# A change to a kernel

A Trainium2 kernel in Tile. Each change is traced through the code before it is run; then its result is given, and at the end why.

## The inputs

From the reference program:

~~~python
D_MODEL = 1024
BATCH = 1
SEQ = 1024
DEPTH = 1
EPS = 1e-6
CHUNK = 128
SSD_INNER = D_MODEL
SSD_HEADDIM = 64
SSD_HEADS = SSD_INNER // SSD_HEADDIM
SSD_GROUPS = 2
SSD_STATE = 128
SSD_CONV = 4
SSD_CONV_DIM = SSD_INNER + 2 * SSD_GROUPS * SSD_STATE
LRU_WIDTH = D_MODEL
LRU_BLOCKS = 4
LRU_BLOCK = LRU_WIDTH // LRU_BLOCKS
LRU_CONV = 4
LRU_C = 8.0
RET_HEADS = 4
RET_QK_DIM = D_MODEL // (2 * RET_HEADS)
RET_V_DIM = D_MODEL // RET_HEADS
RET_WIDTH = RET_HEADS * RET_V_DIM
ROPE_BASE = 10000.0
FFN_DIM = 3 * D_MODEL
FFN_CONV = 3
N_BRANCHES = 3
IN_SPLITS = (SSD_INNER, SSD_CONV_DIM, SSD_HEADS, LRU_WIDTH, LRU_WIDTH,
             RET_HEADS * RET_QK_DIM, RET_HEADS * RET_QK_DIM, RET_WIDTH, RET_WIDTH,
             N_BRANCHES * D_MODEL)
IN_PROJ_DIM = sum(IN_SPLITS)
kernel_name = 'hybrid_ssd_rglru_retention_gated_block'
~~~

The reference program's inputs, by name, type and shape:

~~~text
x: float32 [1, 1024, 1024]
norm_mix: float32 [1, 1024]
w_in: float32 [1, 1024, 10768]
ssd_conv_w: float32 [1, 4, 1536]
ssd_conv_b: float32 [1, 1536]
ssd_dt_bias: float32 [1, 16]
ssd_a_log: float32 [1, 16]
ssd_d: float32 [1, 16]
ssd_norm: float32 [1, 1024]
lru_conv_w: float32 [1, 4, 1024]
lru_conv_b: float32 [1, 1024]
lru_w_a: float32 [1, 4, 256, 256]
lru_b_a: float32 [1, 1024]
lru_w_i: float32 [1, 4, 256, 256]
lru_b_i: float32 [1, 1024]
lru_lambda: float32 [1, 1024]
w_branch: float32 [1, 3, 1024, 1024]
w_o: float32 [1, 1024, 1024]
norm_ffn: float32 [1, 1024]
ffn_w_in: float32 [1, 1024, 6144]
ffn_conv_w: float32 [1, 3, 3072]
ffn_conv_b: float32 [1, 3072]
ffn_w_out: float32 [1, 3072, 1024]
norm_final: float32 [1024]
~~~

## The kernel

This version passes the check below. Parts that the changes do not touch are left out, as marked.

~~~python
import heapq
import numpy as np
import concourse.bass as bass
import concourse.tile as tile
from concourse import mybir
F32 = mybir.dt.float32
F32R = mybir.dt.float32r
AF = mybir.ActivationFunctionType
ALU = mybir.AluOpType
PSUM = bass.MemoryType.PSUM
DRAM = bass.MemoryType.DRAM
P = 128
T = 1024
D = 1024
KT = D // P
H = 512
NF = 24
EPS = 1e-6
W = H + 4
O = 4
SLOTS = {
    "E": 8,
    "C": 12,
    "L": 4,
    "K": 2,
    "AH": 6, "AL": 6,
# ... lines 27 to 44 left out
class Plan:
# ... lines 46 to 48 left out
    def buf(self, name, tag, shape=(P, W), dt=F32):
        return Buf(name, tag, shape, dt)
    def op(self, engs, fn, r=(), w=(), prio=0.0, table=None):
        o = Op()
        o.engs, o.fn, o.prio, o.table = engs, fn, prio, table
# ... lines 54 to 83 left out
    def schedule(self, slots):
# ... lines 85 to 99 left out
        done = []
# ... lines 101 to 118 left out
        while events:
# ... lines 120 to 138 left out
            for e in engines:
# ... lines 140 to 188 left out
                dur = o.engs[e]
# ... lines 190 to 203 left out
        return sorted(ops, key=lambda o: (o.start, o.idx))
def fap(ap, n):
    return ap
class K:
# ... lines 208 to 210 left out
        self.now = 0.0
        self.nconv = 0
    def act(self, out, in_, func=AF.Copy, r=(), w=(), n=H, prio=None, scale=None, bias=None):
        kw = {}
        dur = 0.093 + 0.000833 * n
        def fn(e):
            kw = {}
            if scale is not None:
                kw["scale"] = scale() if callable(scale) else scale
# ... lines 220 to 226 stand in the diff
        engs = {"DVE": d}
        if pool and not any(b.tag in PSUMS for b in list(r) + list(w)):
            engs["POOL"] = 0.15 + 0.0021 * n
        return self.pl.op(engs, fn, r, w, self.now if prio is None else prio)
    def gps(self, fn, r, w, n=H, prio=None):
        return self.pl.op({"POOL": 0.15 + 0.0021 * n}, fn, r, w, self.now if prio is None else prio)
    def pe(self, fn, dur, r, w, prio=None):
        return self.pl.op({"PE": dur}, fn, r, w, self.now if prio is None else prio)
    def dma(self, out, in_, r, w, kb=256, prio=None):
        self.pl.op({"DMA": max(0.46, kb / 360.0)}, lambda e: e.dma_start(out(), in_()), r, w,
                   self.now if prio is None else prio)
    def E(self, name, tag="E"):
        return self.pl.buf(name, tag)
    def R(self, name, tag, n=H):
        return self.pl.buf(name, tag, (P, n), F32R)
    def PS(self, name, tag="pc"):
        return self.pl.buf(name, tag, (P, H))
    def dram(self, name):
        b = self.pl.buf(name, None)
        b.t = self.dpool.tile([P, H], F32, name=name)
        return b
    def store(self, d, src, prio=None):
        self.dma(lambda: d.t, lambda: src.t[:, O:], [src], [d], prio=prio)
    def load(self, name, tag, d, prio=None):
        b = self.E(name, tag)
        self.dma(lambda: b.t[:, O:], lambda: d.t, [d], [b], prio=prio)
        return b
    def load_in(self, name, tag, ap, prio=None):
        b = self.E(name, tag)
        n = 1
        for s in ap.shape[1:]:
            n *= s
# ... lines 259 to 265 stand in the diff
        lead, step = self.SETS[name][1:3]
        def get(p, half, t, pr, again=False):
            key = p + 4 * half, t
            if not callable(raws):
                return raws[key[0]][t]
            if again or key not in raw:
                raw[key] = raws(*key, pr)
            return raw[key]
        def split(key, p, b, pr):
# ... lines 275 to 286 left out
        for m, key in enumerate(self.OPS):
            for n, p in enumerate(order):
                pr = t - lead + step * m + 0.6 * n
                x = lambda half, tok, again=False: get(p, half, tok, pr - self.RAW, again)
                if key == "T1":
                    t1 = sub(key, p, x(0, 1), x(0, 0), pr)
                    a, b = x(0, 0), x(1, 1)
                    self.vec(lambda e, a=a, b=b, t1=t1: e.tensor_tensor(
                        a.t[:, O:], b.t[:, O:], t1.t, ALU.subtract), [b, t1], [a], prio=pr)
                elif key == "T2":
                    split(key, p, x(0, 0), pr)
                elif key == "T3":
                    sub(key, p, x(1, 1), x(0, 1), pr)
                elif key == "T4":
                    sub(key, p, x(1, 0, True), x(0, 0), pr)
# ... lines 302 to 311 stand in the diff
            q.raw, q.sums, q.A, q.ps, q.e, q.done = {}, {}, {}, {}, {}, set()
        def load(q, t, strips):
            for s in strips:
                b = q.k.pl.buf(f"wr{s}_{q.name}{len(q.done)}", "WR", (P, KT * P))
                q.k.dma(lambda b=b: b.t, lambda s=s: q.src[:, s * KT * P : (s + 1) * KT * P], [], [b], kb=512,
                        prio=t - q.k.STRIP + 0.1 * s)
                q.raw[s] = b
            q.sums, q.A = {}, {}
        def block(q, key):
            b, h = q.raw[int(key[1]) - 1], int(key[2]) - 1
            return b, (lambda: b.t[:, h * H : (h + 1) * H])
        SUMS = {"S1": ("A21", "A22", ALU.add), "S2": ("S1", "A11", ALU.subtract),
                "S3": ("A11", "A21", ALU.subtract), "S4": ("A12", "S2", ALU.subtract)}
        def operand(q, key, t):
            if key[0] == "A":
                return q.block(key)
            if key not in q.sums:
# ... lines 329 to 336 left out
                q.k.vec(lambda e: e.tensor_tensor(s.t, aap(), bap(), op), [a, b], [s], prio=t - 1.0)
                q.sums[key] = (s, lambda: s.t)
            return q.sums[key]
        def prep(q, prods, t, step):
            for n, j in enumerate(prods):
                key = q.k.PROD[j][0]
                pr = t + n * step - q.k.PREP
                b, ap = q.operand(key, pr)
                h = q.k.R(f"{q.name}{key}h", "AH")
                l = q.k.R(f"{q.name}{key}l", "AL")
                q.k.act(lambda h=h: h.t, ap, r=[b], w=[h], prio=pr)
# ... lines 348 to 361 stand in the diff
                ps = q.ps[bank]
                ah, al = q.A[j]
                for m, p in enumerate(q.order):
                    bh, bl = q.bset[bop, p]
                    def fn(e, m=m, p=p, bh=bh, bl=bl, ah=ah, al=al, ps=ps, start=start):
                        c = slice(p * P, (p + 1) * P)
                        kw = dict(skip_group_check=True)
# ... lines 369 to 396 stand in the diff
        mid = [j for j in self.ALL if j not in first and j not in late]
        prog = [(q, first, (0,)) for q in qs[:early]]
        prog += [(q, mid, (0, 1)) for q in qs[:early]]
        prog += [(q, [j for j in self.ALL if j not in late], (0, 1)) for q in qs[early:]]
        prog += [(q, late, (0, 1)) for q in qs if late]
        t = self.now
        for q, prods, strips in prog:
            step = paces[qs.index(q)] / 7
            q.load(t, strips)
            q.prep(prods, t, step)
            q.run(prods, t, step)
            t += step * len(prods)
        self.now = t
    def out_buf(self, name, buf, ap, ps, func=AF.Copy, tag="E"):
        o = self.E(f"o_{name}", tag) if ps else buf
        if ps or func != AF.Copy:
            self.act(lambda: o.t[:, O:], ap, func, r=[buf], w=[o])
        return o
    def use_func(self, dst, func=AF.Copy):
        def use(s, half, buf, ap, ps):
            d = dst(s, half)
            self.store(d, self.out_buf(d.name, buf, ap, ps, func))
        return use
    def conv(self, raw, halo, w, b, taps, name):
        cv = self.E(f"cv_{name}")
        if halo is None:
            self.vec(lambda e: e.memset(raw.t[:, O - 3 : O], 0.0), [], [raw], n=3, pool=True)
        else:
            self.vec(lambda e: e.tensor_copy(raw.t[:, O - 3 : O], halo()), [self.halo], [raw], n=3)
        self.act(lambda: cv.t[:, O:], lambda: raw.t[:, O:], AF.Identity, r=[raw], w=[cv],
                 scale=lambda: w(taps - 1), bias=b)
# ... lines 428 to 434 stand in the diff
        def use(s, half, buf, ap, ps):
            ch = chan(s)
            d = dst(s, half)
            raw = self.out_buf(d.name, buf, ap, ps)
            h0 = nq % 4 * 8 + s * 4
            hs = slice(h0, h0 + 3)
            cv = self.conv(raw, (lambda: self.halo.t[:, hs]) if half else None,
                           lambda k: w(ch, k), lambda: b(ch), taps, d.name)
            if not half:
                self.vec(lambda e: e.tensor_copy(self.halo.t[:, hs], raw.t[:, W - 3 :]), [raw], [self.halo], n=3)
            if func is not None:
                self.act(lambda: cv.t[:, O:], lambda: cv.t[:, O:], func, r=[cv], w=[cv])
            self.store(d, cv)
        return use
    def rstd(self, acc, n, name):
        ps = self.PS(f"ss_{name}")
        self.pe(lambda e: e.matmul(ps.t, self.c["ones"], acc.t[:, O:], start=True, stop=True), 0.86,
                [acc], [ps])
        self.act(lambda: acc.t[:, O:], lambda: ps.t, AF.Ln, r=[ps], w=[acc], scale=1.0 / n,
                 bias=lambda: self.c["eps"])
        self.act(lambda: acc.t[:, O:], lambda: acc.t[:, O:], AF.Exp, r=[acc], w=[acc], scale=-0.5)
    def sum_sq(self, ps, sqs, first, last):
        def fn(e):
            for n, sq in enumerate(sqs):
                for s in range(4):
                    e.matmul(ps.t[:, s : s + 1], sq.t[:, O + s * P : O + (s + 1) * P], self.c["ones"][:, :1],
                             start=first and n == 0 and s == 0, stop=last and n == len(sqs) - 1, skip_group_check=True)
        self.pe(fn, 0.86 * len(sqs), sqs, [ps])
    def rstd_ps(self, ps, n, tmp):
        r = lambda: tmp.t[:, O : O + 4]
        self.act(r, lambda: ps.t[:, :4], AF.Sqrt, r=[ps], w=[tmp], n=4, scale=1.0 / n,
                 bias=lambda: self.c["eps"])
        self.vec(lambda e: e.reciprocal(r(), r()), [tmp], [tmp], dur=0.1)
        self.pe(lambda e: [e.matmul(ps.t[:, s * P : (s + 1) * P], tmp.t[:, O + s, None].to_broadcast([P, P]),
                                    self.c["ident"], start=True, stop=True) for s in range(4)], 0.87, [tmp], [ps])
        return ps
    def add_sq(self, acc, b, name, tag="L", tmp=None, pool=True):
        if acc.writer is None:
            self.act(lambda: acc.t[:, O:], lambda: b.t[:, O:], AF.Square, r=[b], w=[acc])
        else:
            sq = tmp or self.E(f"sq_{name}", tag)
            self.act(lambda: sq.t[:, O:], lambda: b.t[:, O:], AF.Square, r=[b], w=[sq])
            self.vec(lambda e: e.tensor_tensor(acc.t[:, O:], acc.t[:, O:], sq.t[:, O:], ALU.add),
                     [acc, sq], [acc], pool=pool)
# ... lines 479 to 485 stand in the diff
        op = 0.07 + 0.00105 * n
        def absx(e_):
            e, s, s2 = tmp()
            v.scalar_tensor_tensor(e, x(), -1.0, x(), ALU.mult, ALU.max)
        def head(e_):
            e, s, s2 = tmp()
            v.tensor_scalar(s, e, 2.0, None, ALU.add)
            v.reciprocal(s, s)
            v.tensor_tensor(s, s, e, ALU.mult)
            v.tensor_tensor(s2, s, s, ALU.mult)
            v.tensor_scalar(e, s2, 1.0 / 19, None, ALU.mult)
        def steps(ds):
            def fn(e_):
# ... lines 499 to 502 left out
        def tail(e_):
# ... lines 504 to 541 left out
        self.Bdt = self.fixed("dt_", None)
        self.Bcc = self.fixed("cc_", None)
        self.Bcar = self.fixed("car_", None)
    def fixed(self, name, t):
        b = self.pl.buf(name, None)
# ... lines 547 to 549 left out
    def start(self):
        pl, c = self.pl, self.c
        x = [[None, None] for _ in range(KT)]
        acc = [self.E(f"acc_mix{t}", "K") for t in range(2)]
        self.now = -100.0
        wdt = pl.buf("wdt", "L", (P, KT * 16))
        self.dma(lambda: wdt.t, lambda: self.i["w_dt"], [], [wdt], kb=64)
# ... lines 557 to 562 stand in the diff
            for k in range(KT):
                self.now = self.START[0] + self.START[1] * t + 0.7 * k
                x[k][t] = self.load_in(f"x{k}_{t}", "C" if k % 4 < 3 else "E",
                                       self.i["xT"][k][:, t * H : (t + 1) * H])
                self.add_sq(acc[t], x[k][t], f"x{k}_{t}")
                self.pe(lambda e, k=k, t=t, pdt=pdt: e.matmul(
                    pdt.t[:16, :], wdt.t[:, k * 16 : k * 16 + 16], x[k][t].t[:, O:],
                    start=(k == 0), stop=(k == KT - 1)), 1.7 if 4 * t + k < 3 else 0.86, [wdt, x[k][t]], [pdt])
            ps = self.PS(f"ss_mix{t}")
            self.now = -100.0 + self.START[2] * t
            self.sum_sq(ps, [acc[t]], True, True)
# ... lines 574 to 583 left out
        self.now = self.TDT
# ... lines 585 to 590 left out
        tmp = self.E("sp_tmp", "L")
# ... lines 592 to 597 left out
        ch = lambda ap: ap.rearrange("p (c h) -> p c h", h=16)
# ... lines 599 to 622 left out
        pr = self.PS("ps_acs")
        self.pe(lambda e: [e.transpose(pr.t[:, s * P : (s + 1) * P], tm.t[:, s * P : (s + 1) * P].bitcast(F32),
                                       c["ident"]) for s in range(4)], 0.4, [tm], [pr])
        self.Brow = self.R("acs_row", "HL")
# ... lines 627 to 636 left out
        acc = [self.E(f"acc_ssd{t}", "K") for t in range(2)]
# ... lines 638 to 666 left out
    def ssd_pair(self, j, t, g, cm, btm, cbt, car, pd, zd, yd, acc, now):
# ... lines 668 to 671 left out
        self.now = now
# ... lines 673 to 676 left out
        xs = self.load(f"xs{nm}", "L", pd["xs", j, t])
# ... lines 678 to 680 left out
        xdt, xds = self.E(f"xdt{nm}", "C"), self.E(f"xds{nm}", "C")
# ... lines 682 to 687 left out
        pss = self.PS(f"ps_st{nm}")
        self.pe(lambda e: [e.matmul(pss.t[:, s * P : (s + 1) * P], at(btm, s), at(xds, s), start=True, stop=True)
                           for s in range(ns)], 0.22 * ns, [btm, xds], [pss])
        sv = self.E(f"sv{nm}", "C")
        carap = lambda: car.t[:, O + co : O + co + P]
        if t == 0:
            self.vec(lambda e: e.tensor_copy(at(sv, 1), pss.t[:, :P]), [pss], [sv], n=P)
        else:
            self.act(lambda: at(sv, 0), carap, r=[car], w=[sv], n=P)
        for s in range(1 if t == 0 else 0, ns):
            for hh in range(2):
                q = slice(hh * 64, hh * 64 + 64)
                last = t == 0 and s == 3
# ... lines 701 to 714 stand in the diff
            for s in range(4):
                self.act(lambda mt=mt, s=s: at(mt, s), lambda pa=pa, s=s: pa.t[:, s * P : (s + 1) * P], AF.Relu,
                         r=[pa, self.Bdt], w=[mt], n=P, scale=-1.0,
                         bias=lambda hh=hh, s=s: self.acs[:, 4 * t + s, h0 + hh, None])
            self.act(lambda mt=mt: mt.t[:, O:], lambda mt=mt: mt.t[:, O:], AF.Exp, r=[mt], w=[mt], scale=-1.0)
            self.vec(lambda e, mt=mt: e.tensor_tensor(mt.t[:, O:], mt.t[:, O:], cbt.t[:, O:], ALU.mult),
                     [mt, cbt], [mt], pool=True)
            m.append(mt)
        pso = self.PS(f"ps_of{nm}")
        s0 = 1 if t == 0 else 0
        self.pe(lambda e: [e.matmul(pso.t[:, s * P : (s + 1) * P], at(sv, s), at(cm, s), start=True, stop=True)
                           for s in range(s0, 4)], 0.22 * (4 - s0), [sv, cm], [pso])
        lo = s0 * P
        self.vec(lambda e: e.tensor_tensor(e_.t[:, O + lo :], pso.t[:, lo:], e_.t[:, O + lo :], ALU.mult),
                 [pso, e_], [e_])
        psy = self.PS(f"ps_y{nm}")
        def diag(e):
            for s in range(4):
                for hh in range(2):
# ... lines 734 to 740 stand in the diff
                 [xs, e_], [xs], pool=True)
        sz = self.load(f"sz{nm}", "L", zd[j, t])
        self.vec(lambda e: e.tensor_tensor(xs.t[:, O:], xs.t[:, O:], sz.t[:, O:], ALU.mult), [xs, sz], [xs],
                 pool=True)
        self.store(yd[j][t], xs)
        if j == 0:
            self.act(lambda: acc[t].t[:, O:], lambda: xs.t[:, O:], AF.Square, r=[xs], w=[acc[t]])
        else:
            self.act(lambda: sz.t[:, O:], lambda: xs.t[:, O:], AF.Square, r=[xs], w=[sz])
            self.vec(lambda e: e.tensor_tensor(acc[t].t[:, O:], acc[t].t[:, O:], sz.t[:, O:], ALU.add),
                     [acc[t], sz], [acc[t]], pool=True)
    def lru(self, xd, gd, yd, p0, unit):
        c = self.c
        n = 0
        for b in range(4):
            wts = []
            self.now = p0 + n * unit
            for e_ in range(2):
                j = 2 * b + e_
                raw = self.load_in(f"lw{j}", "L", self.i["w_lru"][j])
                wh, wl = self.R(f"lwh{j}", "C"), self.R(f"lwl{j}", "C")
# ... lines 762 to 765 left out
            for t in range(2):
                self.now = p0 + n * unit
                n += 1
                xb, xr = [], []
# ... lines 770 to 779 left out
    def lru_tile(self, j, t, wt, x, xr, gd, yd):
        c = self.c
        nm = f"{j}_{t}"
        wh, wl = wt
        ps = []
        for g in range(2):
            p_ = self.PS(f"ps_l{nm}{g}")
            def fn(e, g=g, p_=p_):
                for k in range(2):
                    s = slice((2 * g + k) * P, (2 * g + k + 1) * P)
                    h, l = xr[k]
# ... lines 791 to 797 stand in the diff
        self.act(lambda: tt.t[:, o], lambda: ps[0].t, AF.Sigmoid, r=[ps[0]], w=[tt],
                 bias=lambda: c["lru_b_a"][:, j : j + 1])
        self.act(lambda: ig.t[:, o], lambda: ps[1].t, AF.Sigmoid, r=[ps[1]], w=[ig],
                 bias=lambda: c["lru_b_i"][:, j : j + 1])
        self.act(lambda: q.t[:, o], lambda: tt.t[:, o], AF.Exp, r=[tt, self.Bcc], w=[q],
                 scale=lambda: self.cc[:, j : j + 1])
        self.act(lambda: tt.t[:, o], lambda: tt.t[:, o], AF.Tanh, r=[tt, self.Bcc], w=[tt],
                 scale=lambda: self.cc[:, j : j + 1])
        self.act(lambda: sq.t[:, o], lambda: q.t[:, o], AF.Square, r=[q], w=[sq])
        self.vec(lambda e: e.scalar_tensor_tensor(tt.t[:, o], sq.t[:, o], 1.0, tt.t[:, o], ALU.add, ALU.mult),
                 [sq, tt], [tt])
        self.act(lambda: tt.t[:, o], lambda: tt.t[:, o], AF.Sqrt, r=[tt], w=[tt], scale=-1.0)
        mul = lambda a, b_: self.vec(lambda e: e.tensor_tensor(a.t[:, o], a.t[:, o], b_.t[:, o], ALU.mult),
                                     [a, b_], [a], pool=True)
        mul(ig, x)
# ... lines 813 to 823 stand in the diff
    def ret(self, qd, kd, vd, sgd, yd, gl, p0, unit):
        n = 0
        for h in range(4):
            tbl = self.load_in(f"tbl{h}", "C", self.i["ret_tbl"][h])
            car = self.E(f"rcar{h}", "C")
            for t in range(2):
                self.now = p0 + n * unit
                n += 1
                self.ret_half(h, t, tbl, car, qd, kd, vd, sgd, yd, gl[h])
    def ret_half(self, h, t, tbl, car, qd, kd, vd, sgd, yd, gamma):
# ... lines 834 to 845 left out
        self.act(lambda ktm=ktm: ktm.t[:, o], lambda pt=pt: pt.t, r=[pt], w=[ktm],
                 scale=lambda h=h: c["k_dec"][:, h : h + 1])
# ... lines 848 to 852 left out
        self.vec(lambda e, sc=sc, psc=psc, tbl=tbl: e.tensor_tensor(
            c3(sc.t[:, o]), c3(psc.t), at(tbl, 0)[:, None, :].to_broadcast([P, 4, P]), ALU.mult),
            [psc, tbl], [sc])
        qx = self.E(f"qx{nm}", "C")
        self.vec(lambda e, qx=qx, q=q, tbl=tbl: e.tensor_tensor(
            c3(qx.t[:, o]), c3(q.t[:, o]), at(tbl, 1)[:, None, :].to_broadcast([P, 4, P]), ALU.mult),
            [q, tbl], [qx], pool=True)
# ... lines 860 to 868 left out
        for e_ in range(2):
# ... lines 870 to 879 left out
            for s in range(1 if t == 0 else 0, ns):
                last = t == 0 and s == 3
# ... lines 882 to 886 left out
        for e_ in range(2):
            py = self.PS(f"ps_ry{nm}{e_}")
            def fn(e, py=py, x=vt[e_], s_=st[e_], sc=sc, qx=qx, t=t):
# ... lines 890 to 899 left out
        acc = self.E(f"racc{nm}", "L")
# ... lines 901 to 903 left out
        for e_ in range(2):
            sg = self.load(f"sg{nm}{e_}", "L", sgd[2 * h + e_, t])
            for a in (acc, sg):
                self.vec(lambda e, y=ys[e_], a=a: e.tensor_tensor(
                    y.t[:, o], y.t[:, o], a.t[:, o], ALU.mult), [ys[e_], a], [ys[e_]], pool=True)
            self.store(yd[2 * h + e_][t], ys[e_])
    def record(self, gl):
        i, c = self.i, self.c
        o = slice(O, W)
        dr = self.dram
        R4 = range(4)
# ... lines 915 to 923 stand in the diff
                return pd.setdefault((kind, base + s, half), self.dram(f"{kind}{base + s}_{half}"))
            return dst
        cw = lambda ch, k: c["ssd_conv_w"][:, ch * 4 + k : ch * 4 + k + 1]
# ... lines 927 to 960 stand in the diff
        yd = [[[dr(f"yd{b}_{k}_{t}") for t in range(2)] for k in range(KT)] for b in range(3)]
        rs = self.ssd(pd, sub("z"), yd[0], tssd + self.CORE[0], self.UNIT[0])
        self.ret(sub("q"), sub("k"), sub("v"), sub("g"), yd[2], gl, tret + self.CORE[1], self.UNIT[1])
        self.lru(sub("lx"), sub("ly"), yd[1], tlru + self.CORE[2], self.UNIT[2])
        self.now = tend
        md = None
        for nb, b in enumerate((0, 2, 1)):
            self.now = now = self.now + self.SETS[f"y{b}"][0]
            def raws(k, t, pr, b=b):
                x = self.load(f"yl{b}_{k}{t}", "C", yd[b][k][t], prio=pr)
                if b == 0:
                    self.act(lambda: x.t[:, o], lambda: x.t[:, o], r=[x], w=[x], prio=pr + 3.0,
                             scale=lambda: c["ssd_norm"][:, k : k + 1])
# ... lines 974 to 976 left out
            nd = {}
            specs = []
            res = [[None, None] for _ in range(KT)]
            for j in R4:
                def use(s, half, buf, ap, ps, j=j, nb=nb, b=b, md=md, nd=nd, res=res):
                    k = j + 4 * s
                    g = self.load(f"gl{b}_{k}{half}", "L" if nb < 2 or j < 2 else "L", pd["gt", b, k, half],
                                  prio=self.now - self.XL)
                    if b == 0:
                        self.vec(lambda e: e.tensor_tensor(g.t[:, o], g.t[:, o], rs[half].t[:, o], ALU.mult),
                                 [g, rs[half]], [g], pool=True)
                    if ps:
                        out = self.E(f"m{b}_{k}{half}", self.rtag(j, 0) if nb == 2 else "E")
                    else:
                        out = buf
                    self.vec(lambda e: e.tensor_tensor(out.t[:, o], ap(), g.t[:, o], ALU.mult),
                             [buf, g], [out], pool=not ps)
                    if nb:
                        m = self.load(f"ml{b}_{k}{half}", "L", md[k, half], prio=self.now - self.XL)
                        self.vec(lambda e: e.tensor_tensor(out.t[:, o], out.t[:, o], m.t[:, o], ALU.add),
                                 [out, m], [out], pool=True)
                    if nb < 2:
                        nd[k, half] = dr(f"md{nb}_{k}{half}")
                        self.store(nd[k, half], out)
                    else:
                        res[k][half] = out
                specs.append((i["w_branch"][b, j], f"br{b}{j}", use, self.rtag(j, 0) if nb == 2 else "E"))
            self.quads(specs, bset, R4, [self.QT] * 4, self.SETS[f"y{b}"][3])
            md = nd
        now = self.now + self.SETS["mg"][0]
        bset = self.build_set(res, R4, "mg", now)
        self.now = now
        acc = [self.E(f"acc_ffn{t}", "K") for t in range(2)]
        x2 = [[None, None] for _ in range(KT)]
        xd = {}
        specs = []
        for j in R4:
            def use(s, half, buf, ap, ps, j=j):
# ... lines 1015 to 1034 stand in the diff
        fw = lambda ch, k: c["ffn_conv_w"][:, ch * 3 + k : ch * 3 + k + 1]
        fb = lambda ch: c["ffn_conv_b"][:, ch : ch + 1]
        gd = {}
        specs = []
        for f in range(NF):
# ... lines 1040 to 1046 stand in the diff
                    if not half:
                        self.vec(lambda e: e.tensor_copy(self.halo.t[:, hs], raw.t[:, W - 3 :]), [raw],
                                 [self.halo], n=3)
# ... lines 1050 to 1066 stand in the diff
                return self.load(f"gl{ch}_{k}{t}", "C", gd[8 * ch + k, t], prio=pr)
            bset = self.build_set(raws, R4, f"g{ch}", now)
            self.now = now
            nd = {}
            specs = []
# ... lines 1072 to 1081 stand in the diff
                    else:
                        self.add_sq(acc[half], out, f"e{k}{half}", tmp=x, pool=j < 2)
                        x3[k][half] = out
# ... lines 1085 to 1091 stand in the diff
            gn = lambda k: c["norm_final"][:, k : k + 1]
            shared = self.SHARED[t]
            self.now += self.FINW
            for k in shared:
                b = x3[k][t]
                self.act(lambda b=b: b.t[:, o], lambda b=b: b.t[:, o], r=[b], w=[b], scale=lambda k=k: gn(k))
# ... lines 1098 to 1100 left out
            for k in shared + [k for k in range(KT) if k not in shared]:
# ... lines 1102 to 1115 left out
    PREP, RAW, STRIP = 14.0, 3.0, 9.0
# ... lines 1117 to 1120 left out
        "y1": (-6.0, -10.0, 5.0, 3),
        "mg": (15.0, 12.5, 8.5, 9),
        "h2": (19.0, 10.0, 5.5, 2),
        "g0": (51.0, 10.0, 7.0, 3),
        "g1": (67.0, 10.0, 12.0, 7),
        "g2": (-8.0, 15.0, 4.5, 20),
# ... lines 1127 to 1135 stand in the diff
        o = slice(O, W)
        def use(s, half, buf, ap, ps):
            if half not in tabs:
                hc = slice(half * H, (half + 1) * H)
                tabs[half] = [self.load_in(f"{n}{h}{half}", "E", self.i[n][:, hc], prio=self.now - 10)
                              for n in ("cos", "sin")]
            cos, sin = tabs[half]
            b = self.out_buf(f"rot{h}{s}{half}", buf, ap, ps)
            t = self.E(f"rt{h}{s}{half}")
            for a, z in ((0, 64), (64, 0)):
                self.vec(lambda e, a=a, z=z: e.tensor_tensor(
                    t.t[a : a + 64, o], b.t[z : z + 64, o], sin.t[z : z + 64, o], ALU.mult), [b, sin], [t])
            self.vec(lambda e: e.tensor_tensor(b.t[:, o], b.t[:, o], cos.t[:, o], ALU.mult), [b, cos], [b],
                     pool=True)
            self.vec(lambda e: e.tensor_tensor(b.t[:, o], b.t[:, o], t.t[:, o], ALU.add), [b, t], [b], pool=True)
            d = pd["qk"[s], h, half] = self.dram(f"rot{'qk'[s]}{h}{half}")
            self.store(d, b)
        return use
# ... lines 1154 to 1158 left out
                tc.tile_pool(name="dram", bufs=1, space=DRAM) as dpool:
# ... lines 1160 to 1175 left out
def pairs():
    z0, xbc, dt, ly, lx, q, k, vv, rg, gt = np.cumsum([0, 1024, 1536, 16, 1024, 1024, 512, 512, 1024, 1024])
# ... lines 1178 to 1197 left out
    o["w_quads"] = strips(w, cols)
# ... lines 1199 to 1260 left out
~~~

## The check

Each version is built for the chip and then run in the instruction-level simulator with its race detector on. The run must end, and the outputs must be finite and agree with the reference within bounds. A version can fail by a data race, a semaphore race, a deadlock, NaN or inf, wrong values, a read of memory that it has not written, or a refusal by the build. The simulator fills memory that was never written with NaN and refuses most reads of bytes that still belong to an earlier tile. Tile gives a tile its slot at its first write; tiles of one tag take their slots in the order in which the code first writes them, while other ready work may be reordered; a deadlock over slots is found when the kernel is built. The race detector takes semaphore waits and drains, with what follows from them, as order. Queue order serves between TensorE's matmuls and transposes, except in the row-tile case below; on another engine it does not order a compute instruction's write after an earlier compute instruction's read, whatever the distance. It also counts as data races, when nothing orders them, two engines on one PSUM bank and 32-partition quadrant, reads included; two matmuls from different row tiles of one tiling mode into one bank and quadrant; and two Pool instructions in which different Q7 cores both read or both write the same 16 partitions, the cores being counted from each operand's start partition. A wait on an engine's compute instruction covers its earlier compute instructions. Most reads of SBUF or PSUM bytes last written under another tensor's name are refused, padding included.

## Change 1, to the kernel above

~~~diff
--- before.py
+++ after.py
@@ -220,7 +220,7 @@
             if bias is not None:
                 kw["bias"] = bias() if callable(bias) else bias
             e.activation(out(), in_(), func, **kw)
-        dur += 0.093 * ((scale is not None and callable(scale)) + (bias is not None))
+        dur += (0.093 if n > P else 0.025) * ((scale is not None and callable(scale)) + (bias is not None))
         return self.pl.op({"ACT": dur}, fn, r, w, self.now if prio is None else prio, TABLES.get(func))
     def vec(self, fn, r, w, n=H, prio=None, pool=False, fast=False, dur=None):
         d = dur if dur else 0.07 + (0.00055 if fast else 0.00105) * n
@@ -259,7 +259,7 @@
         assert n <= H
         self.dma(lambda: b.t[:, O : O + n], lambda: ap, [], [b], kb=n / 2, prio=prio)
         return b
-    OPS = ("B11", "B21", "T1", "T2", "T3", "T4", "B22")
+    OPS = ("B11", "B21", "T1", "T2", "T3", "B22", "T4")
     def build_set(self, raws, order, name, t):
         res = {}
         raw = {}
@@ -302,10 +302,10 @@
                 else:
                     split(key, p, x(int(key[1]) - 1, int(key[2]) - 1), pr)
         return res
-    QT = 84 * 0.2135
+    QT = 84 * 0.2322
     PROD = {1: ("A11", "B11", "x"), 6: ("S2", "T2", "y"), 2: ("A12", "B21", "x"), 7: ("S3", "T3", "y"),
             5: ("S1", "T1", "z"), 4: ("A22", "T4", "y"), 3: ("S4", "B22", "z")}
-    ALL = (1, 5, 6, 2, 7, 4, 3)
+    ALL = (1, 5, 6, 2, 7, 3, 4)
     class Quad:
         def __init__(q, k, src, bset, order, name, use, tag="E"):
             q.k, q.src, q.bset, q.order, q.name, q.use, q.tag = k, src, bset, order, name, use, tag
@@ -348,14 +348,18 @@
                 q.k.vec(lambda e, l=l, ap=ap, h=h: e.tensor_tensor(l.t, ap(), h.t.bitcast(F32), ALU.subtract),
                         [b, h], [l], pool=True, prio=pr)
                 q.A[j] = (h, l)
-        def comb(q, out, a, bank, pr):
-            ps = q.ps[bank]
-            q.k.vec(lambda e: e.tensor_tensor(out.t[:, O:], a.t[:, O:], ps.t, ALU.add), [a, ps], [out], prio=pr)
+        def copy(q, out, oap, a, aap, pr):
+            q.k.act(oap, aap, r=[a], w=[out], prio=pr)
         def run(q, prods, t, step):
             k = q.k
+            sb = lambda b: (lambda: b.t[:, O:])
+            pp = lambda b: (lambda: b.t)
             for n, j in enumerate(prods):
                 _, bop, bank = k.PROD[j]
                 pr, end = t + n * step, t + (n + 1) * step
+                if j == 6 and "y" not in q.ps:
+                    y = q.ps["y"] = k.PS(f"y_{q.name}", "pd")
+                    q.copy(y, pp(y), q.e[1], sb(q.e[1]), pr - 1.5)
                 start = bank not in q.ps
                 if start:
                     q.ps[bank] = k.PS(f"{bank}_{q.name}", "pd")
@@ -369,28 +373,36 @@
                         e.matmul(ps.t, ah.t[:, c], bh.t, start=(start and m == 0), stop=False, **kw)
                         e.matmul(ps.t, ah.t[:, c], bl.t, start=False, stop=False, **kw)
                         e.matmul(ps.t, al.t[:, c], bh.t, start=False, stop=(m == 3), **kw)
-                    k.pe(fn, 3 * 0.2145, [ah, al, bh, bl], [ps], prio=pr + 0.01 * m)
+                    k.pe(fn, 3 * 0.2322, [ah, al, bh, bl], [ps], prio=pr + 0.01 * m)
                 q.done.add(j)
                 k.now = end
-                sb = lambda j: (lambda b=q.e[j]: b.t[:, O:])
-                if j in (1, 6, 7):
-                    o = q.e[{1: 1, 6: 2, 7: 3}[j]] = k.E(f"e{j}_{q.name}", q.tag)
                 if j == 1:
-                    k.act(lambda o=o: o.t[:, O:], lambda ps=ps: ps.t, r=[ps], w=[o], prio=end)
+                    if 6 in prods:
+                        y = q.ps["y"] = k.PS(f"y_{q.name}", "pd")
+                        q.copy(y, pp(y), ps, pp(ps), end)
+                    else:
+                        e1 = q.e[1] = k.E(f"e1_{q.name}")
+                        q.copy(e1, sb(e1), ps, pp(ps), end)
                 elif j == 2:
-                    q.use(0, 0, ps, lambda ps=ps: ps.t, True)
-                elif j in (6, 7):
-                    q.comb(o, q.e[1], "y", end)
+                    q.use(0, 0, ps, pp(ps), True)
+                elif j == 6:
+                    e2 = q.e[2] = k.E(f"e6_{q.name}", q.tag)
+                    q.copy(e2, sb(e2), ps, pp(ps), end)
+                elif j in (5, 7) and not {5, 7} <= q.done:
+                    e3 = q.e[3] = k.E(f"e{j}_{q.name}", q.tag)
+                    q.copy(e3, sb(e3), ps, pp(ps), end)
                 elif j == 4:
-                    q.comb(q.e[1], q.e[1], "y", end)
-                    q.use(1, 0, q.e[1], sb(1), False)
+                    q.use(1, 0, ps, pp(ps), True)
                 elif j == 3:
-                    q.comb(q.e[2], q.e[2], "z", end)
-                    q.use(0, 1, q.e[2], sb(2), False)
+                    e2 = q.e[2]
+                    k.vec(lambda e, e2=e2, ps=ps: e.tensor_tensor(e2.t[:, O:], e2.t[:, O:], ps.t, ALU.add),
+                          [e2, ps], [e2], prio=end)
+                    q.use(0, 1, e2, sb(e2), False)
                 if j in (5, 7) and {5, 7} <= q.done:
-                    q.comb(q.e[3], q.e[3], "z", end)
-                if j in (4, 5, 7) and {4, 5, 7} <= q.done:
-                    q.use(1, 1, q.e[3], sb(3), False)
+                    e3 = q.e[3]
+                    k.vec(lambda e, e3=e3, ps=ps: e.tensor_tensor(e3.t[:, O:], e3.t[:, O:], ps.t, ALU.add),
+                          [e3, ps], [e3], prio=end)
+                    q.use(1, 1, e3, sb(e3), False)
     def quads(self, specs, bset, order, paces, early, defer=False):
         qs = [self.Quad(self, w, bset, order, name, use, tag) for w, name, use, tag in specs]
         first, late = (1, 2), (5, 3) if defer else ()
@@ -428,7 +440,7 @@
         for s in range(1, taps):
             self.vec(lambda e, s=s: e.scalar_tensor_tensor(
                 cv.t[:, O:], raw.t[:, O - s : W - s], w(taps - 1 - s), cv.t[:, O:], ALU.mult, ALU.add),
-                [raw, cv], [cv])
+                [raw, cv], [cv], dur=0.66)
         return cv
     def use_conv(self, dst, chan, w, b, taps, func, after=None):
         nq = self.nconv = self.nconv + 1
@@ -479,7 +491,7 @@
     def scale_by(self, b, g, r):
         rap = lambda: r.t if r.tag == "pc" else r.t[:, O:]
         self.vec(lambda e: e.scalar_tensor_tensor(b.t[:, O:], b.t[:, O:], g(), rap(), ALU.mult, ALU.mult),
-                 [b, r], [b])
+                 [b, r], [b], dur=0.66)
     def softplus(self, out, w, x, tmp, n):
         v = self.nc.vector
         bufs = [b for b in w]
@@ -557,6 +569,12 @@
         self.vec(lambda e: e.tensor_tensor(
             wdt.t.rearrange("p (k h) -> p k h", h=16), wdt.t.rearrange("p (k h) -> p k h", h=16),
             c["norm_mix"][:, :, None].to_broadcast([P, KT, 16]), ALU.mult), [wdt], [wdt], n=128)
+        zero = self.E("zero", "L")
+        self.vec(lambda e: e.memset(zero.t[:, :H], 0.0), [], [zero])
+        half16 = lambda n: zero.t[:, : H // 2].bitcast(mybir.dt.bfloat16)[:, :n]
+        for n in range(SLOTS["pd"]):
+            b = self.PS(f"prime{n}", "pd")
+            self.pe(lambda e, b=b: e.matmul(b.t, half16(P), half16(H), start=True, stop=True), 0.43, [zero], [b])
         dtc = []
         for t in range(2):
             pdt = self.PS(f"ps_dt{t}", "pd")
@@ -701,14 +719,14 @@
                 self.vec(lambda e, s=s, hh=hh, q=q, last=last: e.scalar_tensor_tensor(
                     (carap() if last else at(sv, s + 1))[:, q], at(sv, s)[:, q],
                     self.dec[:, 4 * t + s, h0 + hh, None], pss.t[:, s * P : (s + 1) * P][:, q],
-                    ALU.mult, ALU.add), [sv, pss, self.Bdt], [car] if last else [sv], n=64)
+                    ALU.mult, ALU.add), [sv, pss, self.Bdt], [car] if last else [sv], dur=0.19)
         e_ = self.E(f"e{nm}", "C")
         m = []
         for hh in range(2):
             pa = self.PS(f"ps_a{nm}{hh}")
             self.pe(lambda e, pa=pa, hh=hh: e.matmul(
                 pa.t, self.sel[:, 16 * t + h0 + hh, None].to_broadcast([P, P]), self.Brow.t,
-                start=True, stop=True), 0.2135, [self.Brow], [pa])
+                start=True, stop=True), 0.2322, [self.Brow], [pa])
             q = slice(hh * 64, hh * 64 + 64)
             self.act(lambda q=q, pa=pa: e_.t[q, O:], lambda q=q, pa=pa: pa.t[q, :], AF.Exp, r=[pa], w=[e_])
             mt = self.E(f"mt{nm}{hh}", "C")
@@ -734,7 +752,7 @@
                     q = O + s * P + hh * 64
                     e.matmul(psy.t[hh * 64 : hh * 64 + 64, s * P : (s + 1) * P], xdt.t[:, q : q + 64],
                              at(m[hh], s), start=True, stop=True)
-        self.pe(diag, 1.2, [xdt] + m, [psy])
+        self.pe(diag, 1.1, [xdt] + m, [psy])
         self.vec(lambda e: e.scalar_tensor_tensor(xs.t[:, O:], xs.t[:, O:], c["ssd_d"][:, j : j + 1], psy.t,
                                                   ALU.mult, ALU.add), [xs, psy], [xs])
         self.vec(lambda e: e.tensor_tensor(xs.t[:, O + lo :], xs.t[:, O + lo :], e_.t[:, O + lo :], ALU.add),
@@ -791,7 +809,7 @@
                     e.matmul(p_.t, wh.t[:, s], h.t, start=(k == 0), stop=False)
                     e.matmul(p_.t, wh.t[:, s], l.t, start=False, stop=False)
                     e.matmul(p_.t, wl.t[:, s], h.t, start=False, stop=(k == 1))
-            self.pe(fn, 6 * 0.2135, [wh, wl] + [a for b in xr for a in b], [p_])
+            self.pe(fn, 6 * 0.2322, [wh, wl] + [a for b in xr for a in b], [p_])
             ps.append(p_)
         tt, q, sq, ig = (self.E(f"{n}{nm}", g) for n, g in (("lt", "C"), ("lq", "C"), ("ls", "C"), ("li", "L")))
         o = slice(O, W)
@@ -813,11 +831,11 @@
         mul(ig, tt)
         if t == 0:
             self.vec(lambda e: e.tensor_tensor_scan(tt.t[:, o], q.t[:, o], ig.t[:, o], 0.0, ALU.mult, ALU.add),
-                     [q, ig], [tt])
+                     [q, ig], [tt], dur=1.15)
             self.vec(lambda e: e.tensor_copy(self.lcar[:, j : j + 1], tt.t[:, W - 1 :]), [tt], [self.Bcar], n=1)
         else:
             self.vec(lambda e: e.tensor_tensor_scan(tt.t[:, o], q.t[:, o], ig.t[:, o], self.lcar[:, j : j + 1],
-                                                    ALU.mult, ALU.add), [q, ig, self.Bcar], [tt])
+                                                    ALU.mult, ALU.add), [q, ig, self.Bcar], [tt], dur=1.15)
         gl = self.load(f"lg{nm}", "L", gd[j, t])
         mul(tt, gl)
         self.store(yd[j][t], tt)
@@ -915,9 +933,6 @@
         bset = self.start()
         pd = {}
         self.now = 0.0
-        wq = iter(range(100))
-        src = lambda: i["w_quads"][next(wq)]
-        F1, F2 = self.PACE
         order1 = range(4)
         def named(kind, base):
             def dst(s, half):
@@ -927,34 +942,40 @@
         cb = lambda ch: c["ssd_conv_b"][:, ch : ch + 1]
         lw = lambda ch, k: c["lru_conv_w"][:, ch * 4 + k : ch * 4 + k + 1]
         lb = lambda ch: c["lru_conv_b"][:, ch : ch + 1]
-        specs, paces, tnow = [], [], [0.0]
-        def q(name, use, pace):
-            specs.append((src(), name, use, "E"))
-            paces.append(pace)
-            tnow[0] += pace
+        uses = {}
         for j in R4:
-            q(f"z{j}", self.use_func(named("z", 2 * j), AF.Silu), F1)
-        q("B", self.use_conv(named("B", 0), lambda s: 8 + s, cw, cb, 4, AF.Silu), F1)
-        q("C", self.use_conv(named("C", 0), lambda s: 10 + s, cw, cb, 4, AF.Silu), F1)
+            uses["z", j] = self.use_func(named("z", 2 * j), AF.Silu)
+        uses["B", 0] = self.use_conv(named("B", 0), lambda s: 8 + s, cw, cb, 4, AF.Silu)
+        uses["C", 0] = self.use_conv(named("C", 0), lambda s: 10 + s, cw, cb, 4, AF.Silu)
         for j in R4:
-            q(f"xs{j}", self.use_conv(named("xs", 2 * j), lambda s, j=j: 2 * j + s, cw, cb, 4, AF.Silu), F1)
-        tssd = tnow[0]
+            uses["xs", j] = self.use_conv(named("xs", 2 * j), lambda s, j=j: 2 * j + s, cw, cb, 4, AF.Silu)
         for j in R4:
-            q(f"lx{j}", self.use_conv(named("lx", 2 * j), lambda s, j=j: 2 * j + s, lw, lb, 4, None), F2)
+            uses["lx", j] = self.use_conv(named("lx", 2 * j), lambda s, j=j: 2 * j + s, lw, lb, 4, None)
         for h in R4:
-            q(f"qk{h}", self.use_rot(pd, h), F2)
+            uses["qk", h] = self.use_rot(pd, h)
         for j in R4:
-            q(f"v{j}", self.use_func(named("v", 2 * j)), F2)
-        tret = tnow[0]
+            uses["v", j] = self.use_func(named("v", 2 * j))
         for j in R4:
-            q(f"g{j}", self.use_func(named("g", 2 * j), AF.Silu), F2)
+            uses["g", j] = self.use_func(named("g", 2 * j), AF.Silu)
         for j in R4:
-            q(f"ly{j}", self.use_func(named("ly", 2 * j), AF.Gelu_apprx_tanh), F2)
-        tlru = tnow[0]
+            uses["ly", j] = self.use_func(named("ly", 2 * j), AF.Gelu_apprx_tanh)
         for b in range(3):
             for j in R4:
-                q(f"gt{b}{j}", self.use_func(lambda s, half, b=b, j=j: pd.setdefault(
-                    ("gt", b, j + 4 * s, half), self.dram(f"gt{b}_{j + 4 * s}_{half}")), AF.Sigmoid), F2)
+                uses[f"gt{b}", j] = self.use_func(lambda s, half, b=b, j=j: pd.setdefault(
+                    ("gt", b, j + 4 * s, half), self.dram(f"gt{b}_{j + 4 * s}_{half}")), AF.Sigmoid)
+        index = {key: n for n, key in enumerate(uses)}
+        order = [(kind, j) for kind, js in self.ORDER for j in js]
+        assert sorted(order) == sorted(uses)
+        specs, paces, tend_of = [], [], {}
+        tnow = 0.0
+        for kind, j in order:
+            specs.append((i["w_quads"][index[kind, j]], f"{kind}{j}", uses[kind, j], "E"))
+            paces.append(self.PACES.get(kind, self.PACE))
+            tnow += paces[-1]
+            tend_of[kind] = tnow
+        tssd = max(tend_of[x] for x in ("z", "B", "C", "xs"))
+        tret = max(tend_of[x] for x in ("qk", "v", "g"))
+        tlru = max(tend_of[x] for x in ("lx", "ly"))
         self.quads(specs, bset, order1, paces, self.SETS["h"][3])
         tend = self.now
         sub = lambda kind: {(j, t): pd[kind, j, t] for kk, j, t in [k for k in pd if k[0] == kind]}
@@ -1015,20 +1036,22 @@
                 k = j + 4 * s
                 x = self.load_in(f"xx{k}{half}", "L", i["xT"][k][:, half * H : (half + 1) * H], prio=self.now - self.XL)
                 out = self.E(f"x2_{k}{half}", self.rtag(j, 1)) if ps else buf
-                self.vec(lambda e: e.tensor_tensor(out.t[:, o], ap(), x.t[:, o], ALU.add), [buf, x], [out],
+                self.vec(lambda e: e.tensor_tensor(x.t[:, o], ap(), x.t[:, o], ALU.add), [buf, x], [x],
                          pool=not ps)
+                self.act(lambda: out.t[:, o], lambda: x.t[:, o], r=[x], w=[out],
+                         scale=lambda: c["norm_ffn"][:, k : k + 1])
                 xd[k, half] = dr(f"xd{k}{half}")
-                self.store(xd[k, half], out)
-                self.add_sq(acc[half], out, f"f{k}{half}", tmp=x)
+                self.store(xd[k, half], x)
+                self.add_sq(acc[half], x, f"f{k}{half}", tmp=x)
                 x2[k][half] = out
             specs.append((i["w_o"][j], f"wo{j}", use, self.rtag(j, 1)))
         self.quads(specs, bset, R4, [self.QT] * 4, self.SETS["mg"][3], defer=True)
+        tail = self.now
         for t in range(2):
-            ps = self.PS(f"ss_ffn{t}")
-            self.sum_sq(ps, [acc[t]], True, True)
-            self.rstd_ps(ps, D, acc[t])
-            for k in range(KT):
-                self.scale_by(x2[k][t], lambda k=k: c["norm_ffn"][:, k : k + 1], ps)
+            self.now = tail - (self.LATE[0] if t == 0 else 0.0)
+            self.rstd(acc[t], D, f"ffn{t}")
+        rf = acc
+        self.now = tail
         now = self.now + self.SETS["h2"][0]
         bset = self.build_set(x2, R4, "h2", now)
         self.now = now
@@ -1040,7 +1063,9 @@
             cvs = {}
             def use(s, half, buf, ap, ps, f=f, cvs=cvs):
                 if s == 0:
-                    raw = self.out_buf(f"fa{f}{half}", buf, ap, ps)
+                    raw = self.E(f"o_fa{f}{half}") if ps else buf
+                    self.vec(lambda e: e.tensor_tensor(raw.t[:, o], ap(), rf[half].t[:, o], ALU.mult),
+                             [buf, rf[half]], [raw], pool=not ps)
                     hs = slice(f % 4 * 8, f % 4 * 8 + 3)
                     cv = self.conv(raw, (lambda: self.halo.t[:, hs]) if half else None,
                                    lambda k: fw(f, k), lambda: fb(f), 3, f"fa{f}{half}")
@@ -1050,17 +1075,21 @@
                     self.act(lambda: cv.t[:, o], lambda: cv.t[:, o], AF.Gelu_apprx_tanh, r=[cv], w=[cv])
                     cvs[half] = (cv, cv)
                 else:
-                    cvs[half, 1] = buf
+                    cvs[half, 1] = self.out_buf(f"fu{f}{half}", buf, ap, ps)
                 if half in cvs and (half, 1) in cvs:
                     a, u = cvs[half][0], cvs[half, 1]
                     self.vec(lambda e: e.tensor_tensor(a.t[:, o], a.t[:, o], u.t[:, o], ALU.mult), [a, u], [a],
                              pool=True)
+                    if f >= 2 * KT:
+                        self.vec(lambda e: e.tensor_tensor(a.t[:, o], a.t[:, o], rf[half].t[:, o], ALU.mult),
+                                 [a, rf[half]], [a], pool=True)
                     gd[f, half] = dr(f"g{f}{half}")
                     self.store(gd[f, half], a)
             specs.append((i["ffn_in"][f], f"ff{f}", use, "E"))
         self.quads(specs, bset, R4, [self.QT] * NF, self.SETS["h2"][3])
         acc = [self.E(f"acc_fin{t}", "K") for t in range(2)]
         x3 = [[None, None] for _ in range(KT)]
+        x1 = xd
         for ch in range(3):
             now = self.now + self.SETS[f"g{ch}"][0]
             def raws(k, t, pr, ch=ch):
@@ -1072,10 +1101,19 @@
             for j in R4:
                 def use(s, half, buf, ap, ps, j=j, ch=ch, xd=xd, nd=nd):
                     k = j + 4 * s
+                    if ch == 0:
+                        nd[k, half] = dr(f"xe{ch}{k}{half}")
+                        self.store(nd[k, half], self.out_buf(f"fo{k}{half}", buf, ap, ps))
+                        return
                     x = self.load(f"xl{ch}_{k}{half}", "L", xd[k, half], prio=self.now - self.XL)
                     out = self.E(f"x3_{ch}{k}{half}", self.rtag(j, 2) if ch == 2 else "E") if ps else buf
                     self.vec(lambda e: e.tensor_tensor(out.t[:, o], ap(), x.t[:, o], ALU.add), [buf, x], [out],
                              pool=not ps)
+                    if ch == 1:
+                        y = self.load(f"xr{k}{half}", "L", x1[k, half], prio=self.now - self.XL)
+                        for a, op in ((rf[half], ALU.mult), (y, ALU.add)):
+                            self.vec(lambda e, a=a, op=op: e.tensor_tensor(
+                                out.t[:, o], out.t[:, o], a.t[:, o], op), [out, a], [out], pool=True)
                     if ch < 2:
                         nd[k, half] = dr(f"xe{ch}{k}{half}")
                         self.store(nd[k, half], out)
@@ -1085,7 +1123,9 @@
                 specs.append((i["ffn_out"][ch, j], f"fo{ch}{j}", use, self.rtag(j, 2) if ch == 2 else "E"))
             self.quads(specs, bset, R4, [self.QT] * 4, self.SETS[f"g{ch}"][3], defer=ch == 2)
             xd = nd
+        tail = self.now
         for t in range(2):
+            self.now = tail - (self.LATE[1] if t == 0 else 0.0)
             ps = self.PS(f"ss_fin{t}")
             self.sum_sq(ps, [acc[t]], True, True)
             self.rstd_ps(ps, D, acc[t])
@@ -1127,9 +1167,13 @@
     }
     START = (-93.0, 43.0, 49.0, 9.0, -13.0)
     XL = 9.0
+    LATE = (0.0, 0.0)
     CORE = (20.0, -65.0, 20.0)
     TDT = 66.0
-    PACE = (22.5, 25.0)
+    PACE, PACES = 25.0, dict(z=22.5, B=22.5, C=22.5, xs=22.5)
+    A4 = (0, 1, 2, 3)
+    ORDER = (("z", A4), ("B", (0,)), ("C", (0,)), ("xs", A4), ("lx", A4), ("qk", A4), ("v", A4), ("g", A4),
+             ("ly", A4), ("gt0", A4), ("gt1", A4), ("gt2", A4))
     UNIT = (18.0, 22.0, 25.0)
     def use_rot(self, pd, h):
         tabs = {}
~~~

### Trace

1. The hunks in order:
   - `act`, `conv`, `scale_by`, scan, `pe` figures: planner durations only.
   - `OPS`: T4 is prepared after B22, so `bset` tiles are written in another order.
   - `QT`, `ALL`: pace constant; products now run 1,5,6,2,7,3,4.
   - `copy`/`run`: ScalarE seeds PSUM tile `y` (tag "pd"); e1, e2, e3 change; the `use` calls move.
   - `start`: `zero` (tag "L") and one `prime` matmul per "pd" slot.
   - `record`: projections go through `uses`, `ORDER`, `PACES`.
   - `wo`, FFN, `ffn_out`: the `norm_ffn` scale is split off, `rf` is applied later, and `xr` reads `x1`.
   - `LATE`: priorities.

2. Durations. `engs = {"DVE": d}` and the `pl.op` durations feed the planner, which sorts by `(o.start, o.idx)`. They change interleaving, not the recorded operands. Closed as timing.

3. Winograd sums. Does each output still get its products?
   - Bank x holds P1, then P1+P2 at j=2, giving `use(0, 0)`.
   - `y` is seeded with P1. j=6 makes it P1+P6, copied to e2. j=7 makes it P1+P6+P7. j=4 adds P4, giving `use(1, 0)`.
   - `z` holds P5 at j=5, copied to e3; at j=7 e3 += y. At j=3 z = P5+P3, and e2 += z gives P1+P6+P5+P3.
   - Deferred order 1,2 / 6,7,4 / 5,3: j=7 copies y to e3, j=5 adds z, j=3 adds P5+P3 to e2.
   
   All four blocks are algebraically right in both orders.

4. Seeding. Does the first matmul on `y` add to the ScalarE data? `start = bank not in q.ps` is False, because "y" was put in `q.ps` by the copy. The Trainium skill's PSUM page says ScalarE writes leave the written-bits alone, and a matmul without the start flag adds only where the bit is set. Each `prime` runs `e.matmul(b.t, half16(P), half16(H), start=True...)` on [128,512], a whole bank, so its bits become set. Later x and z tiles start on the full 128 by 512, which sets them again. `ps_dt` starts on 16 partitions: quadrant 0 is cleared, and by the same page the bits of its columns are set on all 32 partitions of that quadrant. The bits therefore hold for the users printed; other "pd" users in omitted lines are not visible.

5. Prime operands. `zero.t[:, :H]` is memset over 512 floats. `half16` covers 256 floats as 512 bf16 columns, inside the written range; stationary 128 columns, moving 512, output fp32. The operands are legal. `zero` is declared read by each prime and written by the memset, so its slot stays held. Closed.

6. PSUM sharing. `q.copy(y, pp(y), ps, pp(ps), end)` reads x and writes y on ScalarE. Could product 5 or 2 collide? Product 5 goes to the z tile, another bank. Product 2 writes the x tile, which the copy reads, so Tile orders it after the read. Product 6 follows the write of y. Closed by tile dependencies.

7. Order of the `use` calls. The old code called `use(1, 1)` under `{4, 5, 7} <= q.done`, hence at or after j=4 and after `use(1, 0)`. The new code calls it under `if j in (5, 7) and {5, 7} <= q.done`. Running ALL:
   - j=2 calls (0,0).
   - j=7 calls (1,1).
   - j=3 calls (0,1).
   - j=4 calls (1,0).
   
   For early quads without `defer`, `mid` is 5,6,7,3,4 and gives the same order. Channel block s=1 now handles token half 1 before token half 0. Does any `use` carry state from half 0 to half 1?

8. `use_conv` does. With `h0 = nq % 4 * 8 + s * 4`, half 1 runs `e.tensor_copy(raw.t[:, O - 3 : O], halo())` from `self.halo.t[:, hs]`. Only the branch `if not half:` writes those columns, from `raw.t[:, W - 3 :]`.
   - B is the first `use_conv`: nq=1. Block s=0 has hs = 8..10; block s=1 has hs = 12..14.
   - (0,0) writes 8..10. Then (1,1) reads 12..14. Then (0,1) reads 8..10, correctly. Last, (1,0) writes 12..14.
   
   The read of 12..14 is recorded before its only writer. Dependency tracking then makes it a write-after-read, and keeps the read first on every schedule.

9. Could something else have filled 12..14? Among printed lines, halo writers are this copy and the FFN copy, which comes later. C (nq=2) uses 16..22, xs0 (nq=3) 24..30, xs1 (nq=4) 0..6, xs2 (nq=5) returns to 8..14. `ORDER` runs z, then B, C, xs; z uses `use_func`, without halo. So B's half 1 is the first reader of 12..14, with no printed writer. The setup of `halo` is in omitted lines; no memset of it is shown.

10. Consequence. Conv taps s=1..3 read `raw.t[:, O - s : W - s]`, which includes the three copied columns. They pass into `cv` and the store for channels 8+1, tokens 512..514. If the halo was never written, they are the simulator's NaN fill. If an omitted memset exists, the values are finite but wrong. The other convs also fail: xs2's s=1 half 1 takes columns left by B, the last tokens of another channel. Each conv quad has the fault.

11. FFN halo. Only `s == 0` convolves: (0,0) at j=2 writes, (0,1) at j=3 reads. The order is kept. `cvs` combines whichever of (0,half) and (1,half) arrives second, so order there is free. Its s=1 half 0 now comes as PSUM and `out_buf` copies it to an E tile.

12. Delayed RMS scale. `out` holds x·norm_ffn without rstd. The branch fed to the convolution is multiplied by `rf` before the taps, including the columns kept for the halo. The gate for f >= 16 is multiplied by `rf` at once. For f < 16 the sum of ch 0 and ch 1 is multiplied at ch 1 before `y` from `x1` is added. `x1 = xd` is taken before the loop rebinds `xd`, and the x1 tiles were stored earlier. Algebraically consistent.

13. Remaining: `index` follows insertion order z, B, C, xs, lx, qk, v, g, ly, gt, the former `next(wq)` order. e1 now uses tag "E" with 8 slots and is released after the copy to y; the full E total cannot be formed from the printed lines.

14. Forecast. The certain fault is the halo read ahead of its writer for s=1, starting with quad B. With no printed initialisation, the first manifestation expected is a read of never-written SBUF bytes; NaN on the way or finite wrong values are alternatives if the omitted setup differs. The PSUM seeding is riskier on its face but closes.

Verdict before the run: it reads memory that it has not written, or goes out of bounds (chance of passing: 4 in 100).

### Result

The version read memory that it had not written, or went out of bounds.

~~~text
RuntimeError: Attempt to read data for sbuf tensor halo_82 (id: 17) accessed memory that's uninitialized
~~~

## Trying a fix

Steps 7 to 9 found this: halo_82 is `self.halo`, and the uninitialized bytes are most likely its columns 12..14 for quad B. `use(1, 1)` has to follow `use(1, 0)`; gating it in `run` on product 4 mends every conv quad at once.

~~~diff
--- before.py
+++ after.py
@@ -403,5 +403,6 @@
                     k.vec(lambda e, e3=e3, ps=ps: e.tensor_tensor(e3.t[:, O:], e3.t[:, O:], ps.t, ALU.add),
                           [e3, ps], [e3], prio=end)
-                    q.use(1, 1, e3, sb(e3), False)
+                if j in (4, 5, 7) and {4, 5, 7} <= q.done:
+                    q.use(1, 1, q.e[3], sb(q.e[3]), False)
     def quads(self, specs, bset, order, paces, early, defer=False):
         qs = [self.Quad(self, w, bset, order, name, use, tag) for w, name, use, tag in specs]
~~~

Each channel block now handles half 0 before half 1: `ALL` gives (0,0), (0,1), (1,0), (1,1), and the deferred order keeps (1,0) before (1,1). The sum into e3 stays at product 7, before product 4 alters y. The new risk is e3 held longer in tag "E": with the four rotation tables the count reaches about seven of eight. The seeded accumulation, so far unchecked by values, may hide a second fault. Chance of passing: 77 in 100.

The patched version passed the check.

The pass confirms that `use(1, 1)` came too early, and that the seeded accumulation, slots and values hold in this check; the patched version was not run on a chip. The patch cures the fault and keeps the change. It gives up handing out block (1,1) before product 4 and holds e3 longer. That the sum into e3 stays at product 7 is true of `ALL` and of the early quads without `defer`; in the deferred order product 7 only copies y into e3, and the sum comes at product 5. That B's columns 12..14 raised the message rests on omitted setup, as "most likely" allows. No run tested any hunk alone.

## Why change 1 failed

The deciding rule comes from the code: in `use_conv` each half 1 needs the half 0 of its own channel block recorded first, because Tile orders accesses as the code records them and cannot move a later write ahead of a read. That the kernel's own planner, which sorts the operations first, keeps such a pair in recorded order rests on left-out lines of `Plan`. Before the change, the gate `{4, 5, 7} <= q.done` stood after the call for (1,0) at product 4 and so protected these lines.

A chip would be harmed as well: by the code, xs2 would convolve with columns left by B, finite but wrong (not run).

The trace in hindsight. Steps 7 and 8 decided it: step 7 found the lost condition on product 4, and step 8 found the state that depends on it. The "only writer" of step 8 holds only within B, since xs2, with nq=5, also writes 12..14 later. Steps 9 and 10 left open whether an omitted line initialises `halo`; the message settles that the bytes read had not been written. The patched version keeps the PSUM seeding, the primes and the delayed scale of steps 4, 5 and 12, and it passes, so none of them fails this check. The trace named no second fault, and none showed.

To carry over. When a change reorders the products of a blocked multiply, list the order of the consumer callbacks and check each one that carries state, such as a convolution halo, for its first half coming before its second half.
